# A change to a kernel

A Trainium2 kernel in Tile. Each change is traced through the code before it is run; then its result is given, and at the end why.

## The inputs

From the reference program:

~~~python
D_MODEL = 1024
BATCH = 1
SEQ = 2048
DEPTH = 1
MIX_WIDTH = D_MODEL
HG_HEADS = 4
HG_DK = 128
HG_DV = 128
HG_KEY_WIDTH = HG_HEADS * HG_DK
HG_VAL_WIDTH = HG_HEADS * HG_DV
HG_CHUNK = 64
ATT_HEADS = 8
ATT_KV_HEADS = 2
ATT_GROUP = ATT_HEADS // ATT_KV_HEADS
ATT_HD = 64
ATT_Q_WIDTH = ATT_HEADS * ATT_HD
ATT_KV_WIDTH = ATT_KV_HEADS * ATT_HD
WINDOW = 128
ATT_BLOCK = 128
HG_COLS = 2 * HG_KEY_WIDTH + 2 * HG_VAL_WIDTH
ATT_COLS = ATT_Q_WIDTH + 2 * ATT_KV_WIDTH
IN_COLS = HG_COLS + ATT_COLS
D_FF = 2816
CONV_W = 3
EPS = 1e-6
kernel_name = "hymba_hgrn2_swa_sink_convffn"
_drawn_inputs = setup_inputs
def setup_inputs(seed: int = 0) -> dict:
    key = jax.random.key(seed)
    ks = jax.random.split(key, 16)
    f32 = jnp.float32
    nrm = lambda k, shape, s: jax.random.normal(k, shape, f32) * s
    return {
        "x": jax.random.normal(ks[0], (BATCH, SEQ, D_MODEL), f32),
        "norm_mix_w": 1.0 + nrm(ks[1], (DEPTH, D_MODEL), 0.02),
        "w_in": nrm(ks[2], (DEPTH, D_MODEL, IN_COLS), D_MODEL ** -0.5),
        "b_attn": nrm(ks[3], (DEPTH, ATT_COLS), 0.02),
        "lb_logits": nrm(ks[4], (DEPTH + 1, HG_KEY_WIDTH), 0.1),
        "hg_norm_w": 1.0 + nrm(ks[5], (DEPTH, HG_DV), 0.02),
        "sinks": nrm(ks[6], (DEPTH, ATT_HEADS), 0.5),
        "w_out": nrm(ks[7], (DEPTH, MIX_WIDTH, D_MODEL), MIX_WIDTH ** -0.5),
        "norm_ffn_w": 1.0 + nrm(ks[8], (DEPTH, D_MODEL), 0.02),
        "w_gate": nrm(ks[9], (DEPTH, D_MODEL, D_FF), D_MODEL ** -0.5),
        "w_up": nrm(ks[10], (DEPTH, D_MODEL, D_FF), D_MODEL ** -0.5),
        "conv_w": nrm(ks[11], (DEPTH, CONV_W, D_FF), CONV_W ** -0.5),
        "conv_b": nrm(ks[12], (DEPTH, D_FF), 0.02),
        "w_down": nrm(ks[13], (DEPTH, D_FF, D_MODEL), D_FF ** -0.5),
        "final_norm_w": 1.0 + nrm(ks[14], (D_MODEL,), 0.02),
    }
def setup_inputs(seed=0):
    import zlib
    import numpy as np
    out = dict(_drawn_inputs(seed))
    spreads = {}
    factors = {'norm_mix_w': 2.805,
     'b_attn': 12.252,
     'hg_norm_w': 5.616,
     'sinks': 64.0,
     'norm_ffn_w': 4.266,
     'conv_b': 5.941,
     'final_norm_w': 23.56}
    for name, (base, spread) in spreads.items():
        noise = np.random.default_rng([zlib.crc32(name.encode()), seed]).standard_normal(out[name].shape)
        drawn = base * np.exp(spread * noise) if base else spread * noise
        out[name] = __import__('jax').numpy.asarray(drawn.astype(out[name].dtype))
    for name, factor in factors.items():
        out[name] = (out[name] * factor).astype(out[name].dtype)
    return out
~~~

## The kernel

This version passes the check below. Parts that the changes do not touch are left out, as marked.

~~~python
import math
from contextlib import ExitStack, contextmanager
import concourse.bass as bass
import concourse.tile as tile
from concourse import mybir
from concourse._compat import with_exitstack
F32 = mybir.dt.float32
F32R = mybir.dt.float32r
U32 = mybir.dt.uint32
I32 = mybir.dt.int32
AF = mybir.ActivationFunctionType
ALU = mybir.AluOpType
AX = mybir.AxisListType
PSUM = bass.MemoryType.PSUM
P = 128
D = 1024
KT = D // P
S = 2048
HALF = 1024
NH = S // HALF
TT = HALF // P
NB = HALF // 512
HG = 4
ATT_J = 4
HD = 64
FF = 2816
FT = FF // P
EPS = 1e-6
PIECES = [2, 2, 2, 2, 2, 1]
OPS = ["B11", "T1", "B21", "T2", "T3", "B22", "T4"]
QUADS = ["A11", "A12", "A21", "A22"]
PRODUCTS = [("P1", "A11", "B11"), ("P5", "S1", "T1"), ("P6", "S2", "T2"), ("P3", "S4", "B22"),
            ("P7", "S3", "T3"), ("P2", "A12", "B21"), ("P4", "A22", "T4")]
BEHIND = {1: {0: 1}, 2: {0: "pu", 2: "po", 5: "pot"}}
LEVELS = [1, 2, 4, 8, 16, 32, 64]
NEG = -1.0e30
UT = 7
RAW = 3
GB = 3
WARM = 12
TAIL_WARM = 7
LV = 4
ORDER = """
H0 A0 W0 H0 V0 G0 A0 H0 H0 A0 H0 H1 A0 H1 A1 G1 A1 H1 H1 A1 A1 H2 H1 H2 A2 G2 A2 H2 H2 A2 A2 H2 H3 A3 H3 H3 S A3 H3 A3 H3 A3
"""
SPLIT = (0, 4, 1, 5, 2, 6)
@with_exitstack
def hymba_layer(ctx: ExitStack, tc: tile.TileContext, a: dict, out: bass.AP):
    nc = tc.nc
    def pool(name, bufs=1, space=None, stack=ctx, **kw):
        if space is not None:
            kw["space"] = space
        return stack.enter_context(tc.tile_pool(name=name, bufs=bufs, **kw))
    cp = pool("const")
    xp = pool("x")
    wp = pool("w")
    hp = pool("h")
    sp = pool("small", bufs=2)
    sp.tile([P, 16], F32, name="pad", bufs=1)
# ... lines 60 to 62 left out
    atp = pool("atp", bufs=2, space=PSUM)
    spaces = {"mm": mmp, "hg": hgp, "at": atp}
    def ps(kind, name):
        return spaces[kind].tile([P, 512], F32, tag=kind, name=name)
    aux = ("hg", "at")
    def halves():
        return [(b, slice(b * 512, (b + 1) * 512)) for b in range(NB)]
    nmw = cp.tile([P, KT], F32, name="nmw")
    warm, eps = [t[:, i:i + 1] for t in [cp.tile([P, 2], F32, name="warm")] for i in range(2)]
    battn = cp.tile([P, 6], F32, name="battn")
    bq = cp.tile([P, ATT_J], F32, name="bq")
    hgw = cp.tile([P, 1], F32, name="hgw")
    lbm = cp.tile([P, HG], F32, name="lbm")
    nc.scalar.dma_start(nmw, a["norm_mix_w"])
    ones = cp.tile([P, P], F32, name="ones")
    nc.vector.memset(ones, 1.0)
    nc.gpsimd.memset(eps, EPS)
    ones_r = cp.tile([P, P], F32R, name="ones_r")
    nc.vector.memset(ones_r.bitcast(F32), 1.0)
    ident = cp.tile([P, P], F32, name="ident")
    nc.gpsimd.memset(ident, 1.0)
    nc.gpsimd.affine_select(out=ident, in_=ident, compare_op=ALU.is_equal, fill=0.0,
                            base=0, pattern=[[-1, P]], channel_multiplier=1)
    def without_use(bank, n, behind=None):
        with tc.issue_after(behind.ins) if behind else ExitStack():
            for _ in range(n):
                nc.tensor.matmul(bank[:, 0:P], ones, ones, start=True, stop=True)
    without_use(ps("at", "idle"), WARM)
    state = cp.tile([P, HG, P], F32, name="state")
    nc.vector.memset(state, 0.0)
    kc = cp.tile([P, 2, P], F32R, name="kcarry")
    vc = cp.tile([P, P], F32, name="vcarry")
    halo = cp.tile([P, FT, 2], F32, name="halo")
    nc.vector.memset(halo, 0.0)
    class C:
        pass
    marks = {}
    def constants():
        C.own = cp.tile([P, P], F32, name="own")
        C.ownT = cp.tile([P, P], F32, name="ownT")
        C.prevT = cp.tile([P, P], F32, name="prevT")
        for t, op, sgn in ((C.own, ALU.is_ge, 1), (C.ownT, ALU.is_ge, -1), (C.prevT, ALU.is_gt, 1)):
            nc.gpsimd.memset(t, 1.0)
            nc.gpsimd.affine_select(out=t, in_=t, compare_op=op, fill=0.0, base=0,
                                    pattern=[[-sgn, P]], channel_multiplier=sgn)
        C.lmask = {}
        for m in LEVELS[:5]:
            t = cp.tile([P, 64], F32, name=f"lmask{m}")
            nb = 64 // m
            nc.gpsimd.memset(t, 1.0)
            nc.gpsimd.affine_select(out=t, in_=t, compare_op=ALU.is_ge, fill=0.0, base=0,
                                    pattern=[[-2 * m, nb], [0, m]], channel_multiplier=1)
            nc.gpsimd.affine_select(out=t, in_=t, compare_op=ALU.is_ge, fill=0.0, base=m - 1,
                                    pattern=[[2 * m, nb], [0, m]], channel_multiplier=-1)
            C.lmask[m] = t
        C.battn, C.bq, C.hgw = battn, bq, hgw
        nc.sync.dma_start(battn, a["b_attn"])
        nc.vector.tensor_scalar(C.bq, battn[:, 0:ATT_J], 0.125, None, op0=ALU.mult)
        nc.sync.dma_start(C.hgw, a["hg_norm_w"])
        C.sinkb = cp.tile([P, ATT_J, 2], F32, name="sinkb")
        nc.sync.dma_start(C.sinkb.rearrange("p j k -> p (j k)"), a["sinks"].to_broadcast([P, 8]))
        C.nfw = cp.tile([P, KT], F32, name="nfw")
        nc.sync.dma_start(C.nfw, a["norm_ffn_w"])
        C.fnw = cp.tile([P, KT], F32, name="fnw")
        nc.sync.dma_start(C.fnw, a["final_norm_w"])
        C.cw = cp.tile([P, FT, 4], F32, name="cw")
        nc.sync.dma_start(C.cw, a["conv"])
        lbl = cp.tile([P, 2, HG], F32, name="lbl")
        nc.sync.dma_start(lbl, a["lb_logits"])
        nc.vector.tensor_tensor(lbm, lbl[:, 0], lbl[:, 1], op=ALU.max)
        lbe = cp.tile([P, 2, HG], F32, name="lbe")
        nc.vector.tensor_tensor(lbe, lbl, lbm.unsqueeze(1).to_broadcast([P, 2, HG]), op=ALU.subtract)
        nc.scalar.activation(lbe, lbe, AF.Exp)
        nc.vector.tensor_tensor(lbm, lbe[:, 0], lbe[:, 1], op=ALU.add)
        nc.vector.reciprocal(lbm, lbm)
        C.lb = cp.tile([P, HG], F32, name="lb")
        nc.vector.tensor_tensor(C.lb, lbe[:, 0], lbm, op=ALU.mult)
        C.omlb = cp.tile([P, HG], F32, name="omlb")
        nc.vector.tensor_scalar(C.omlb, C.lb, -1.0, 1.0, op0=ALU.mult, op1=ALU.add)
    def rsqrt(ss, n, scale, keep=None, table=False):
        ms = sp.tile([P, n], F32, tag=f"ms{n}", name="ms")
        nc.vector.tensor_scalar(ms, ss, -0.5 * scale, -0.5 * EPS, op0=ALU.mult, op1=ALU.add)
        y = sp.tile([P, n], F32, tag=f"y{n}{keep}", name="y")
# ... lines 146 to 151 left out
        t = sp.tile([P, n], F32, tag=f"t{n}", name="t")
# ... lines 153 to 157 left out
    def raw4(src):
        t = wp.tile([P, D], F32, tag="raw", name="raw", bufs=RAW)
        if src is not None:
            nc.sync.dma_start(t, src)
        return t
    def prep(src, slots=False):
        raw = raw4(src)
        hi, lo = [hp.tile([P, D], F32R, tag="m", name=f"w{t}", bufs=KT) if slots else
                  wp.tile([P, D], F32R, tag=t, name=f"w{t}", bufs=2) for t in ("hi", "lo")]
        nc.scalar.copy(hi, raw)
        nc.vector.tensor_tensor(lo, raw, hi.bitcast(F32), op=ALU.subtract)
        return hi, lo
    def unit(src, X, name, order=range(KT), kind="mm", then={}, behind={}, in_turn=False):
        hi, lo = src if isinstance(src, tuple) else prep(src)
        o = [ps(aux[b] if kind == "aux" else kind, f"{name}{b}") for b in range(NB)]
        order, mark = list(order), None
        for both in [[h] for h in halves()] if in_turn else [halves()]:
            for i, kt in enumerate(order):
                if i in then:
                    then[i]()
                wh, wl = hi[:, kt * P:(kt + 1) * P], lo[:, kt * P:(kt + 1) * P]
                xh, xl = X[kt]
                if i in behind:
                    mark = marks[behind[i]].ins
                with tc.issue_after(mark) if mark else ExitStack():
                    for w, x, f, l in ((wh, xh, kt == order[0], False), (wh, xl, False, False),
                                       (wl, xh, False, kt == order[-1])):
                        for b, bs in both:
                            marks["unit"] = nc.tensor.matmul(o[b], w, x[:, bs], start=f, stop=l)
        return o
    def new_x():
        return (xp.tile([P, HALF], F32R, tag="xh", name="XH", bufs=KT),
                xp.tile([P, HALF], F32R, tag="xl", name="XL", bufs=KT))
    def split(src, w=None, eng=None, dst=None):
        h, l = dst or new_x()
        if w is None:
            nc.scalar.copy(h, src)
            (eng or nc.vector).tensor_tensor(l, src, h.bitcast(F32), op=ALU.subtract)
        else:
            nc.scalar.activation(h, src, AF.Identity, scale=w)
            nc.vector.scalar_tensor_tensor(l, src, w, h.bitcast(F32), op0=ALU.mult, op1=ALU.subtract)
        return h, l
    class Stats:
        def __init__(self, acc, sq=None, k=0):
            self.acc, self.sq, self.k, self.last = acc, sq, k, None
        def halves(self):
            n = self.acc.shape[-1] // 2
            return [Stats(self.acc[:, i * n:(i + 1) * n], self.sq, self.k) for i in range(2)]
        def square(self, src):
            t = self.acc if self.k == 0 else self.sq()[:, 0:src.shape[-1]] if self.sq else src
            r = nc.scalar.activation(t, src, AF.Square)
            self.k += 1
            if self.k > 1:
                self.last = nc.vector.tensor_tensor(self.acc, self.acc, t, op=ALU.add)
            return r
        def add(self, src, apart=False):
            if apart:
                t = self.sq()[:, 0:src.shape[-1]]
                nc.scalar.activation(t, src, AF.Square)
                return t
            self.square(src)
            return self.last
        def inverse(self, keep, last=None):
            n = self.acc.shape[-1]
            nt = n // P
            st = ps("hg", "pst")
            for src in (self.acc, last):
                if src is not None:
                    for c in range(nt):
                        marks["pst"] = nc.tensor.matmul(st[:, c:c + 1], src[:, c * P:(c + 1) * P], ones[:, 0:1],
                                                        start=src is self.acc and (c == 0 or last is None),
                                                        stop=last is None or src is last,
                                                        skip_group_check=last is not None)
            if last is not None:
                without_use(ps("at", "idle"), TAIL_WARM, marks["pst"])
            rs = self.rs = rsqrt(st[:, 0:nt], nt, 1.0 / D, keep, last is not None)
            dg = self.acc
            return nc.vector.tensor_tensor(dg.rearrange("p (c t) -> p c t", t=P),
                                    ident.unsqueeze(1).to_broadcast([P, nt, P]),
                                    rs.unsqueeze(2).to_broadcast([P, nt, P]), op=ALU.mult)
        def column(self):
            n = self.acc.shape[-1]
            rs = self.rs = sp.tile([P, n // P], F32, tag="rs", name="rs")
            row = dp.tile([1, n], F32, name="row")
            nc.sync.dma_start(row, self.acc[0:1])
            nc.sync.dma_start(rs, row.rearrange("o (c t) -> (o t) c", t=P))
        def everywhere(self, part, kinds):
            n = self.acc.shape[-1]
            for b in range(n // 512):
                a = self.acc[:, b * 512:(b + 1) * 512]
                s = ps(kinds[b % 2], "psum")
                marks["psum"] = nc.tensor.matmul(s, ones, a, start=True, stop=True)
                y, t = part("y"), part("t")
                nc.scalar.activation(y, s, AF.Abs_reciprocal_sqrt, scale=1.0 / D, bias=eps)
                nc.vector.tensor_scalar(a, s, -0.5 / D, -0.5 * EPS, op0=ALU.mult, op1=ALU.add)
                nc.scalar.activation(t, y, AF.Square)
                nc.vector.tensor_tensor(t, t, a, op=ALU.mult)
                nc.vector.scalar_tensor_tensor(a, t, 1.5, y, op0=ALU.add, op1=ALU.mult)
        def spread(self, bank=None):
            n = self.acc.shape[-1]
            w = min(n, 512)
            for b in range(n // w):
                pb = ps(aux[b % 2 if bank is None else bank], "pinv")[:, 0:w]
                marks["pinv"] = nc.tensor.matmul(pb, ones, self.acc[:, b * w:(b + 1) * w], start=True, stop=True)
                if bank is not None:
                    return pb
                nc.scalar.copy(self.acc[:, b * w:(b + 1) * w], pb)
    def inv_tile():
        return xp.tile([P, HALF], F32, tag="inv", name="invb", bufs=1)
    def slot(name):
        return hp.tile([P, HALF], F32, tag="m", name=name, bufs=KT)
    def load(hf, X, stage):
        st = Stats(inv_tile())
        for kt in range(KT):
            x = stage()
            X.append(new_x())
            nc.sync.dma_start(x, a["xT"][kt, :, hf * HALF:(hf + 1) * HALF])
            split(x, nmw[:, kt:kt + 1], dst=X[kt])
            st.add(x)
            yield st
    def cut(h, l, src, c):
        r = nc.scalar.copy(h[:, c], src[:, c])
        nc.vector.tensor_tensor(l[:, c], src[:, c], h[:, c].bitcast(F32), op=ALU.subtract)
        return r
    def head(X):
        st = Stats(inv_tile())
        raw = [raw4(None) for _ in range(3)]
        W = [tuple(wp.tile([P, D], F32R, tag=t, name=f"w{t}", bufs=2) for t in ("hi", "lo")) for _ in range(2)]
# ... lines 286 to 301 left out
        def turn(f, *args):
            with tc.issue_after(on_act[-1].ins) if on_act else ExitStack():
                on_act.append(f(*args))
        def tile_of_x(kt):
            X.append(new_x())
            for c in [h for _, h in halves()] if kt == 0 else [slice(0, HALF)]:
                turn(split_w, xt[kt][:, c], nmw[:, kt:kt + 1], [t[:, c] for t in X[kt]])
        def split_w(src, w, dst):
            h, l = dst
            r = nc.scalar.activation(h, src, AF.Identity, scale=w)
            nc.vector.scalar_tensor_tensor(l, src, w, h.bitcast(F32), op0=ALU.mult, op1=ALU.subtract)
            return r
        def step(u, kt):
            hi, lo = [t[:, kt * P:(kt + 1) * P] for t in W[u]]
            xh, xl = X[kt]
            with tc.issue_after(on_pe[-1].ins) if on_pe else ExitStack():
                for w, x, f, l in ((hi, xh, kt == 0, False), (hi, xl, False, False), (lo, xh, False, kt == KT - 1)):
                    for b, bs in halves():
                        r = nc.tensor.matmul(o[u][b], w, x[:, bs], start=f, stop=l)
                on_pe.append(r)
# ... lines 322 to 339 left out
        F = tuple(hp.tile([P, D], F32R, tag="m", name=f"w{t}", bufs=KT) for t in ("hi", "lo"))
# ... lines 341 to 346 left out
        with tc.issue_after(on_pe[-1].ins):
            st.everywhere(lambda name: slot(name)[:, 0:512], aux)
            st.column()
        with tc.issue_after(marks["psum"].ins):
            f0 = unit(F, X, "f", kind="aux")
        return o, st.acc, st.rs, f0, summed
    def first_unit(X, i, then={}, kind="mm"):
        return unit(a["w_att"][ATT_J + i], X, "kv", kind=kind, then=then)
    def rows(kv):
        return slice(kv * HD, (kv + 1) * HD)
    def att_keys(hf, kv, invb, p):
        KS = p.tile([P, 2, P + HALF], F32R, name="KS")
        V = p.tile([P, 1 + TT, P], F32, name="V")
# ... lines 360 to 362 left out
        kT, vT = [p.tile([P, HALF], F32, tag="t4", name=n, bufs=2) for n in ("kT", "vT")]
        for jj, dst in ((ATT_J, kT), (ATT_J + 1, vT)):
            o = kv[jj - ATT_J]
            for b, bs in halves():
                nc.vector.tensor_tensor(dst[:, bs], o[b], invb[:, bs], op=ALU.mult)
                nc.scalar.activation(dst[:, bs], dst[:, bs], AF.Identity, bias=C.battn[:, jj:jj + 1])
        for kv in range(2):
            r, other = rows(kv), rows(1 - kv)
            nc.scalar.copy(KS[r, kv, P:], kT[r])
            nc.vector.tensor_tensor(KS[other, kv, P:], kT[r], KS[r, kv, P:].bitcast(F32), op=ALU.subtract)
        for b in range(NB):
            pv = ps("at", "pv")
            for i in range(4):
                t0 = (b * 4 + i) * P
                nc.tensor.transpose(pv[:, i * P:(i + 1) * P], vT[:, t0:t0 + P], ident)
            nc.scalar.copy(V[:, 1 + 4 * b:5 + 4 * b].rearrange("p a b -> p (a b)"), pv)
        if hf + 1 < NH:
            nc.vector.tensor_copy(kc, KS[:, :, HALF:HALF + P])
            nc.vector.tensor_copy(vc, V[:, TT])
        return KS, V
    def attend(hf, j, X, invb, KS, V, mix, p):
        o = unit(a["w_att"][j], X, "q")
        qT = slot(f"att{j}")
        for b, bs in halves():
            nc.vector.scalar_tensor_tensor(qT[:, bs], o[b], 0.125, invb[:, bs], op0=ALU.mult, op1=ALU.mult)
            nc.scalar.activation(qT[:, bs], qT[:, bs], AF.Identity, bias=C.bq[:, j:j + 1])
        yield
        scs = []
        for g in range(NB):
            sc = p.tile([P, 2, 4, P], F32, tag="sc", name="sc", bufs=2)
            gs = slice(g * 512, (g + 1) * 512)
            for kv in range(2):
                r, other = rows(kv), rows(1 - kv)
                qh, ql = [p.tile([P, 512], F32R, tag="pp", name=n, bufs=4) for n in ("qh", "ql")]
                nc.scalar.copy(qh[r], qT[r, gs])
                nc.scalar.copy(qh[other], qT[r, gs])
                nc.vector.tensor_tensor(ql[r], qT[r, gs], qh[r].bitcast(F32), op=ALU.subtract)
                nc.scalar.copy(ql[other], ql[r].bitcast(F32))
                for i0 in (0, 2):
                    pb = ps("at", "psc")
                    first = hf == 0 and g == 0 and i0 == 0
                    for i in range(2):
                        n = g * 4 + i0 + i
                        w0 = 1 if first and i == 0 else 0
                        o = pb[:, i * 256 + w0 * P:(i + 1) * 256]
                        ks = slice((n + w0) * P, (n + 2) * P)
                        for t, qx in enumerate((qh, ql)):
                            nc.tensor.matmul(o, qx[:, (i0 + i) * P:(i0 + i + 1) * P], KS[:, kv, ks],
                                             start=t == 0, stop=t == 1)
                    pv = pb.rearrange("p (i w k) -> p i w k", i=2, w=2)
                    dst = sc[:, kv, i0:i0 + 2]
                    if first:
                        nc.vector.memset(dst[:, 0], NEG)
                        nc.scalar.copy(dst[:, 1], pv[:, 1, 0])
                    else:
                        nc.scalar.copy(dst, pv[:, :, 0])
                    nc.vector.copy_predicated(
                        dst, C.own.bitcast(U32).unsqueeze(1).to_broadcast([P, 2, P]), pv[:, :, 1])
            m = p.tile([P, 2, 4], F32, tag="mx", name="m", bufs=2)
            nc.vector.tensor_reduce(m.rearrange("p a b -> p (a b)"),
                                    sc.rearrange("p a b c -> p (a b) c"), axis=AX.X, op=ALU.max)
            sk = C.sinkb[:, j].unsqueeze(2).to_broadcast([P, 2, 4])
            nc.vector.tensor_tensor(m, m, sk, op=ALU.max)
            es = p.tile([P, 2, 4], F32, tag="es", name="es", bufs=2)
            nc.vector.tensor_tensor(es, sk, m, op=ALU.subtract)
            nc.vector.tensor_scalar(m, m, -1.0, None, op0=ALU.mult)
            den = p.tile([P, 2, 4], F32, tag="den", name="den", bufs=2)
# ... lines 430 to 435 left out
            nc.vector.reciprocal(den, den)
            nc.vector.tensor_tensor(sc, sc, den.unsqueeze(3).to_broadcast([P, 2, 4, P]), op=ALU.mult)
            scs.append(sc)
        yield
        for g, sc in enumerate(scs):
            pm = []
            for kv in range(2):
                pm.append([p.tile([P, 4, P], F32, tag="pp", name=n, bufs=4) for n in ("po", "pp")])
                pt = ps("at", "ppt")
                for i in range(4):
                    nc.tensor.transpose(pt[:, i * P:(i + 1) * P], sc[:, kv, i], ident)
                ptv = pt.rearrange("p (i q) -> p i q", i=4)
                for dst, mk in zip(pm[kv], (C.ownT, C.prevT)):
                    nc.vector.tensor_tensor(dst, ptv, mk.unsqueeze(1).to_broadcast([P, 4, P]), op=ALU.mult)
            oT = ps("at", "poT")
            first = None
            for i in (3, 2, 1, 0):
                n = g * 4 + i
                noprev = hf == 0 and n == 0
                for prev in (0,) if noprev else (1, 0):
                    for kv in (1, 0):
                        r = rows(kv)
                        with tc.issue_after(first) if first else ExitStack():
                            mm = nc.tensor.matmul(oT[r, i * P:(i + 1) * P], V[:, n + 1 - prev, r], pm[kv][prev][:, i],
                                                  start=noprev or prev == 1, stop=prev == 0)
                        first = first or mm.ins
            gs = slice(g * 512, (g + 1) * 512)
            if j < ATT_J - 1:
                nc.scalar.copy(qT[:, gs], oT)
                mix[4 + j] = qT
            else:
                if g == 0:
                    mix[4 + j] = new_x()
                h, l = mix[4 + j]
                nc.scalar.copy(h[:, gs], oT)
                nc.vector.tensor_tensor(l[:, gs], oT, h[:, gs].bitcast(F32), op=ALU.subtract)
            yield
    def hgrn(hf, h, X, invb, vs, WG, mix, p, fu=None):
        fu = fu or unit(a["w_f"][h], X, "f")
        f = p.tile([P, HALF], F32, tag="f", name="f", bufs=1)
        for b, bs in halves():
            nc.vector.tensor_tensor(f[:, bs], fu[b], invb[:, bs], op=ALU.mult)
            nc.scalar.activation(f[:, bs], f[:, bs], AF.Sigmoid)
        qu = unit(a["w_q"][h], X, "hq")
        q = slot(f"hg{h}")
        for b, bs in halves():
            nc.vector.scalar_tensor_tensor(q[:, bs], qu[b], 128.0 ** -0.5, invb[:, bs], op0=ALU.mult, op1=ALU.mult)
        nc.vector.tensor_scalar(f, f, C.omlb[:, h:h + 1], C.lb[:, h:h + 1], op0=ALU.mult, op1=ALU.add)
        yield
        QK = p.tile([P, 2, HALF], F32, tag="QK", name="QK", bufs=1)
        Q, K = QK[:, 0], QK[:, 1]
        nc.vector.tensor_scalar(K, f, -1.0, 1.0, op0=ALU.mult, op1=ALU.add)
        nc.vector.tensor_tensor(Q, q, f, op=ALU.mult)
        ST = p.tile([P, TT, P], F32, tag="t4", name="ST", bufs=2)
        def summed_products(x, y):
            d = p.tile([P, 2, 512], F32, tag="G", name="dd", bufs=GB)[:, 0]
            both = p.tile([P, 2, 512], F32R, tag="G", name="dh", bufs=GB)
            hi, lo = both[:, 0], both[:, 1]
            nc.vector.tensor_tensor(d, x, y, op=ALU.mult)
            nc.scalar.copy(hi, d)
            nc.vector.tensor_tensor(lo, d, hi.bitcast(F32), op=ALU.subtract)
            o = ps("hg", "pdiag")
            nc.tensor.matmul(o, ones_r, hi, start=True, stop=False)
            marks[1] = nc.tensor.matmul(o, ones_r, lo, start=False, stop=True)
            return o
        for b, bs in halves():
            pd = summed_products(q[:, bs], K[:, bs])
            nc.vector.tensor_tensor(ST[:, 4 * b:4 * b + 4], pd.rearrange("p (i t) -> p i t", i=4),
                                    ident.unsqueeze(1).to_broadcast([P, 4, P]), op=ALU.mult)
        def gate():
            gu = unit(WG.get(h, a["w_g"][h]), X, "g")
            for b, bs in halves():
                nc.vector.tensor_tensor(q[:, bs], gu[b], invb[:, bs], op=ALU.mult)
                nc.scalar.activation(gu[b], q[:, bs], AF.Sigmoid)
                nc.vector.tensor_tensor(q[:, bs], q[:, bs], gu[b], op=ALU.mult)
        if h == HG - 1:
            gate()
            yield
        F, left = f, None
        R = TT // 2
        def place(m, pl):
            plv = pl.rearrange("p (r b c m) -> p r b c m", r=R, c=2, m=m)
            moved, odd = [p.tile([P, R, 64], F32, tag="lv", name=n, bufs=LV) for n in ("moved", "odd")]
            nc.scalar.copy(moved.rearrange("p r (b m) -> p r b m", m=m), plv[:, :, :, 1])
            nc.scalar.dma_start(odd[0:P - m], moved[m:P])
            STv = ST.rearrange("p (c r) (b w m) -> p c r b w m", c=2, w=2, m=m)
            mk = C.lmask[m].bitcast(U32).rearrange("p (b m) -> p b m", m=m)
            mk = mk.unsqueeze(1).to_broadcast([P, R, 64 // m, m])
            nc.vector.copy_predicated(STv[:, 0, :, :, 1], mk, plv[:, :, :, 0])
            r = slice(0, P - m)
            ov = odd[r].rearrange("p r (b m) -> p r b m", m=m)
            return lambda: nc.vector.copy_predicated(STv[r, 1, :, :, 1], mk[r], ov)
        for m in LEVELS:
            nb = HALF // (2 * m)
            nbc = 64 // m
            Fv = F.rearrange("p (b w) -> p b w", w=2)
            part, step = QK.ap[0], QK.ap[-1][0]
            own = bass.AP(QK.tensor, QK.offset + m * step, [part, [(HALF - m) * step, 2], [2 * m * step, nb], [step, m]])
            far = bass.AP(QK.tensor, QK.offset + m * step, [part, [(HALF - m) * step, 2], [2 * m * step, nb // 2],
                                                           [R * P * step, 2], [step, m]])
            if m > 1:
                G = p.tile([P, 2, HALF // 2], F32, tag="G", name="G", bufs=GB)
                nc.scalar.copy(G.rearrange("p t (b c m) -> p t b c m", c=2, m=m), far)
                pl = ps("hg", "plev")
                if m == 32:
                    for c in range(TT):
                        for b in range(2):
                            x = slice(c % R * P + b * 64 + c // R * m, c % R * P + b * 64 + c // R * m + m)
                            nc.tensor.matmul(pl[2 * b * m:2 * b * m + m, c * m:(c + 1) * m], G[:, 1, x], G[:, 0, x],
                                             start=True, stop=True)
                else:
                    for r in range(R):
                        x = slice(r * P, (r + 1) * P)
                        marks[m] = nc.tensor.matmul(pl[:, x], G[:, 1, x], G[:, 0, x], start=True, stop=True)
            else:
                pl = summed_products(Q.rearrange("p (b w) -> p b w", w=2)[:, :, 1], K.rearrange("p (b w) -> p b w", w=2)[:, :, 0])
            done = nc.vector.tensor_tensor(own, own, Fv.rearrange("p b w -> p w b").unsqueeze(3).to_broadcast([P, 2, nb, m]),
                                           op=ALU.mult)
            if left:
                with tc.issue_after(done.ins):
                    left()
                left = None
            if m < 64:
                nc.vector.tensor_tensor(Fv[:, :, 0], Fv[:, :, 0], Fv[:, :, 1], op=ALU.mult)
                F = Fv[:, :, 0]
            else:
                F = sp.tile([P, nb], F32, tag="F", name="F")
                nc.vector.tensor_tensor(F, Fv[:, :, 0], Fv[:, :, 1], op=ALU.mult)
            if m == 1:
                nc.vector.copy_predicated(ST.rearrange("p c (b w) -> p c b w", w=2)[:, :, :, 1],
                                          C.lmask[1].bitcast(U32).unsqueeze(1).to_broadcast([P, TT, 64]),
                                          pl.rearrange("p (c b) -> p c b", c=TT))
            elif m < 32:
                left = place(m, pl)
            elif m == 32:
                for s0 in range(0, P, 2 * m):
                    nc.scalar.copy(ST[s0:s0 + m, :, s0 + m:s0 + 2 * m],
                                   pl[s0:s0 + m, 0:TT * m].rearrange("p (c m) -> p c m", c=TT))
            else:
                for c in range(2):
                    nc.scalar.copy(ST[0:m, c * R:(c + 1) * R, m:],
                                   pl[c * m:(c + 1) * m].rearrange("p (r c m) -> p r c m", c=2, m=m)[:, :, c])
        yield
        v = vs[h]
        Kn = p.tile([P, TT, P], F32, tag="t4", name="Kn", bufs=2)
        for b in range(NB):
            pk = ps("hg", "pkn")
            for i in range(4):
                c = slice((b * 4 + i) * P, (b * 4 + i + 1) * P)
                nc.tensor.transpose(pk[:, i * P:(i + 1) * P], K[:, c], ident)
            nc.scalar.copy(Kn[:, 4 * b:4 * b + 4].rearrange("p a b -> p (a b)"), pk)
        if h == 0:
            p.tile([P, 16], F32, name="pad", bufs=1)
        SS = p.tile([P, TT, P], F32, tag="SS", name="SS", bufs=1)
        for b in range(NB):
            pu = ps("hg", "pu")
            for i in range(4):
                c = 4 * b + i
                marks["pu"] = nc.tensor.matmul(pu[:, i * P:(i + 1) * P], Kn[:, c], v[:, c], start=True, stop=True)
            for i in range(4):
                c = 4 * b + i
# ... lines 597 to 604 left out
        on = p.tile([P, TT, P], F32, tag="t4", name="on", bufs=2)
        ss = p.tile([P, TT], F32, tag="ss", name="ss", bufs=2)
        po = [ps("hg", "po") for _ in range(NB)]
        for c in range(TT):
            cs = slice(c * P, (c + 1) * P)
            prev = state[:, h] if c == 0 else SS[:, c - 1]
            o = po[c // 4][:, c % 4 * P:(c % 4 + 1) * P]
            nc.tensor.matmul(o, ST[:, c], v[:, c], start=True, stop=False)
            marks["po"] = nc.tensor.matmul(o, Q[:, cs], prev, start=False, stop=True)
        for c in range(TT):
            nc.scalar.activation(on[:, c], po[c // 4][:, c % 4 * P:(c % 4 + 1) * P], AF.Square,
                                 accum_out=ss[:, c:c + 1])
        rs = rsqrt(ss, TT, 1.0 / P)
        if h == HG - 1:
            mix[h] = new_x()
        else:
            mix[h] = g
        for b, bs in halves():
            nc.vector.tensor_tensor(on[:, 4 * b:4 * b + 4], po[b].rearrange("p (i t) -> p i t", i=4),
                                    rs[:, 4 * b:4 * b + 4].unsqueeze(2).to_broadcast([P, 4, P]), op=ALU.mult)
        for b, bs in halves():
            pt = ps("hg", "pot")
            for i in range(4):
                marks["pot"] = nc.tensor.transpose(pt[:, i * P:(i + 1) * P], on[:, 4 * b + i], ident)
            nc.vector.scalar_tensor_tensor(g[:, bs], pt, C.hgw, g[:, bs], op0=ALU.mult, op1=ALU.mult)
            if h == HG - 1:
                hi, lo = mix[h]
                nc.scalar.copy(hi[:, bs], g[:, bs])
                nc.vector.tensor_tensor(lo[:, bs], g[:, bs], hi[:, bs].bitcast(F32), op=ALU.subtract)
        nc.vector.tensor_copy(state[:, h], SS[:, TT - 1])
        yield
    def project_v(hf, parts, X, rs, p):
        v = p.tile([P, HG, TT, P], F32, name="v")
        for tt in range(TT):
            o = ps("mm", "pvv")
            t = slice(tt * P, (tt + 1) * P)
            for kt in range(KT):
                hi, lo = parts[kt // 2]
                xh, xl = X[kt]
                c = slice((kt % 2) * 512, (kt % 2 + 1) * 512)
                nc.tensor.matmul(o, xh[:, t], hi[:, c], start=kt == 0, stop=False)
                nc.tensor.matmul(o, xl[:, t], hi[:, c], start=False, stop=False)
                nc.tensor.matmul(o, xh[:, t], lo[:, c], start=False, stop=kt == KT - 1)
            nc.scalar.activation(v[:, :, tt], o.rearrange("p (h d) -> p h d", h=HG), AF.Identity,
                                 scale=rs[:, tt:tt + 1])
        return [v[:, h] for h in range(HG)]
    def split_into(h, l, src, eng=None):
        return (nc.scalar.copy(h, src),
                (eng or nc.vector).tensor_tensor(l, src, h.bitcast(F32), op=ALU.subtract))
    @contextmanager
    def behind(*instructions):
        with ExitStack() as st:
            for i in instructions:
                st.enter_context(tc.issue_after(i.ins))
            yield
    class Operands:
        def __init__(self, p):
            self.p, self.t = p, {}
        def get(self, op, i):
            if (op, i // 2) not in self.t:
                if op in ("B11", "T1", "B21"):
                    pl, tags, n = self.p, ("xh2", "xl2"), 6
                else:
                    pl, tags, n = xp, ("xh", "xl"), KT
                self.t[op, i // 2] = [pl.tile([P, 2, 512], F32R, tag=t, name=op, bufs=n) for t in tags]
            h, l = self.t[op, i // 2]
            return h[:, i % 2], l[:, i % 2]
    def out_proj(hf, M, p):
        order = [0, 4, 1, 5, 2, 6, 7, 3]
        lo, hi = slice(0, 512), slice(512, HALF)
        acc = inv_tile()
        st = Stats(acc)
        sts = [Stats(acc[:, bs], lambda: p.tile([P, 512], F32, tag="ut", name="sq", bufs=UT)) for _, bs in halves()]
# ... lines 678 to 680 left out
        W = [prep(a["w_out"][d], d > 1) for d in range(4)]
# ... lines 682 to 684 left out
        for d, part in parts:
# ... lines 686 to 689 left out
            if d == KT - 2:
                W += [prep(a["w_out"][k]) for k in (d, d + 1)]
                first = prep_pair(a["w_gate"][0], a["w_gate"][1],
                                  lambda n: p.tile([P, D], F32R, tag="ga", name=n, bufs=2),
                                  lambda n: p.tile([P, 512], F32, tag="ut", name=n, bufs=UT))
# ... lines 695 to 697 left out
            if len(part) == 6:
                for b, bs in halves():
                    nc.vector.tensor_tensor(t[:, bs], t[:, bs], o[b], op=ALU.add)
                continue
            k = kept[d] = dp.tile([P, HALF], F32, name=f"keep{hf}{d}")
            u = v[d - 4] if d >= 4 else None
            w = [t[:, bs] if d < KT - 1 else p.tile([P, 512], F32, tag="ut", name="v7", bufs=UT) for _, bs in halves()]
            sums = []
            for b, bs in halves():
                added = nc.vector.tensor_tensor(t[:, bs], t[:, bs], o[b], op=ALU.add)
                if b == 0:
# ... lines 709 to 718 left out
            if d < 4:
                split_into(*ops.get("B11", d), t[:, lo])
                t1 = p.tile([P, 512], F32, tag="ut", name="t1", bufs=UT)
# ... lines 722 to 735 left out
        def leftovers(copied):
            with behind(copied, *last):
                for f in sums:
                    added = f()
            with behind(added):
                first["rest"]()
                nc.vector.tensor_tensor(w[0], w[0], u[:, lo], op=ALU.subtract)
                for i in range(4):
                    marks = split_into(*ops.get("T4", i), w[0] if i == 3 else v[4 + i][:, lo])
            return marks
        return kept, ops, st, first, leftovers
    def prep_pair(src1, src2, home=None, ut=None):
        r1, r2 = raw4(src1), raw4(src2)
        lo, hi = slice(0, 512), slice(512, D)
        def ring():
            return (wp.tile([P, D], F32R, tag="hi", name="whi", bufs=2),
                    wp.tile([P, D], F32R, tag="lo", name="wlo", bufs=2))
        def m(name, shape=[P, D], dt=F32R):
            return hp.tile(shape, dt, tag="m", name=name, bufs=KT)
        A = None if home else ring()
# ... lines 756 to 759 left out
        else:
            S = m("S", [P, D], F32)
            S1, S2, S4 = S[:, lo], S[:, hi], r1[:, hi]
        B = Sh, Sl = [(home or m)(n) for n in ("Sh", "Sl")]
# ... lines 764 to 772 left out
        if not A:
            A = ring()
            split_into(*A, r1)
        R = ring()
        dd = m("S4", [P, 2, 512])
        def rest():
            split_into(*R, r2)
            split_into(dd[:, 0], dd[:, 1], S4)
# ... lines 781 to 785 left out
    def pair_unit(W, ops, p, evac, then={}, behind_first=None):
        before = []
        def prod(o, w, t, more=False):
            with behind(*before) if behind_first else ExitStack():
                before[:] = [product(o, w, t, more)]
        def product(o, w, t, more):
            wh, wl = W[w]
            then.pop(w, lambda: None)()
            for i in range(4):
                xh, xl = ops.get(t, i)
                ws = slice(i * P, (i + 1) * P)
                nc.tensor.matmul(o, wh[:, ws], xh, start=i == 0 and not more, stop=False, skip_group_check=more)
                nc.tensor.matmul(o, wh[:, ws], xl, start=False, stop=False, skip_group_check=more)
                r = nc.tensor.matmul(o, wl[:, ws], xh, start=False, stop=i == 3, skip_group_check=more)
            return r
        def out(o, name):
            t = p.tile([P, 512], F32, tag="ut", name=name, bufs=UT)
            copied[:] = [nc.scalar.copy(t, o)]
            return t
        copied = []
        X = ps("mm", "X")
# ... lines 807 to 810 left out
        Z = ps("at", "Z")
        prod(Z, "A12", "B21")
        evac(0, 0, Z, s1)
        if behind_first:
            Y = ps("hg", "Y")
# ... lines 816 to 824 left out
            X = ps("mm", "X")
# ... lines 826 to 830 left out
        Y = ps("hg", "Y")
# ... lines 832 to 840 left out
    def gate_up(hf, ops, hs, nxt, last, p):
        acts = {op: [dp.tile([P, n, 512], F32, name=f"act{hf}{op}{i}") for i, n in enumerate(PIECES)] for op in OPS}
        lo, hi = slice(0, 512), slice(512, HALF)
        invb = hs.acc
        def ring(name):
            return p.tile([P, 512], F32, tag="ut", name=name, bufs=UT)
        srcs = [w[2 * pr:2 * pr + 2] for pr in range(FT // 2) for w in (a["w_gate"], a["w_up"])]
        for pr in range(FT // 2):
            f0 = 2 * pr
            W, nxt = nxt, None
            ga = [p.tile([P, HALF + 64], F32, tag="ga", name="ga", bufs=2)[:, 0:2 + HALF] for _ in range(2)]
            def gate(i, j, x, y):
                dst = ga[i][:, 2 + j * 512:2 + (j + 1) * 512]
                iv = invb[:, j * 512:(j + 1) * 512]
                if y is not None:
                    nc.vector.tensor_tensor(dst, x, y, op=ALU.add)
                    x = dst
                later.append(lambda: nc.vector.tensor_tensor(dst, x, iv, op=ALU.mult))
                if pr:
                    flush()
            def flush():
                while later:
                    later.pop(0)()
# ... lines 864 to 866 left out
                def behind_first(copied):
                    nonlocal nxt
                    with behind(*last(copied)):
                        nxt = prep_pair(srcs[1][0], srcs[1][1])
# ... lines 871 to 888 left out
            def up(i, j, x, y):
                dst = ys[i][:, j * 512:(j + 1) * 512]
                if y is not None:
                    nc.vector.tensor_tensor(y, x, y, op=ALU.add)
                    x = y
                nc.vector.tensor_tensor(dst, x, dst, op=ALU.mult)
            W = nxt
# ... lines 896 to 913 left out
    def down(hf, kept, acts, p):
        lo, hi = slice(0, 512), slice(512, HALF)
        final = hf + 1 == NH
        NP = len(PIECES)
        def ring(name):
            return p.tile([P, 512], F32, tag="ut", name=name, bufs=UT)
        todo = [(name, w, t, j) for name, w, t in PRODUCTS for j in range(NP)]
        S = {}
        def w_raw(q, j, home=(p, "xl2", 6)):
            pl, tag, n = home
            t = pl.tile([P, PIECES[j], 512], F32, tag=tag, name="wr", bufs=n)
            nc.sync.dma_start(t, a["w_down"][QUADS.index(q), :, 2 * j:2 * j + PIECES[j]])
            return t
        def w_op(w, j):
            if w == "S1":
                r1, r2 = w_raw("A21", j), w_raw("A22", j)
                t = S[j] = p.tile([P, PIECES[j], 512], F32, tag="xh2", name="S", bufs=6)
# ... lines 931 to 943 left out
        def prep_piece(k):
            name, w, op, j = todo[k]
            raw = wp.tile([P, PIECES[j], 512], F32, tag="raw", name="raw", bufs=RAW)
# ... lines 947 to 956 left out
            for t, (pl, tags, n) in zip((raw, src), homes):
                h, l = [pl.tile([P, PIECES[j], 512], F32R, tag=g, name=g + "d", bufs=n) for g in tags]
# ... lines 959 to 962 left out
        def load_h():
            for d in range(KT):
                t = slot(f"h{d}")
                nc.sync.dma_start(t, kept[d])
                hh.append(t)
        def weigh(d, bs):
            t = hh[d][:, bs]
            return nc.scalar.activation(t, t, AF.Identity, scale=C.fnw[:, d:d + 1])
        def add(t, o):
            nc.vector.tensor_tensor(t, t, o, op=ALU.add)
        def done(st, d, bs):
            st.add(hh[d][:, bs])
            weigh(d, bs)
        def product(k, o, d, cols=slice(0, 512)):
            name, _, _, j = todo[k]
            (ah, al), (wh, wl) = ready[k]
            more = name not in ("P1", "P2", "P5")
            n = PIECES[j]
            c = slice(d * P, (d + 1) * P)
            for i in range(n):
                f, l = j == 0 and i == 0 and not more, j + 1 == NP and i + 1 == n
                nc.tensor.matmul(o, wh[:, i, c], ah[:, i, cols], start=f, stop=False, skip_group_check=more)
                nc.tensor.matmul(o, wh[:, i, c], al[:, i, cols], start=False, stop=False, skip_group_check=more)
                nc.tensor.matmul(o, wl[:, i, c], ah[:, i, cols], start=False, stop=l, skip_group_check=more)
        ready = {k: prep_piece(k) for k in range(2)}
        load_h()
        X, xs, acc = [], None, None
        end = len(todo) - NP
        for k, (name, _, _, j) in enumerate(todo):
            if k + 2 < len(todo):
                ready[k + 2] = prep_piece(k + 2)
            if j == 0:
# ... lines 995 to 1000 left out
                if name == "P3":
                    acc = inv_tile() if final else wp.tile([P, HALF], F32, tag="raw", name="sums", bufs=RAW)
                    s1, s2 = [Stats(acc[:, bs], lambda: p.tile([P, 512], F32, tag="ut", name="fsq", bufs=UT))
                              for bs in (lo, hi)]
                if name == "P2" and not final:
                    stage = iter(("xh2", "xl2") * (KT // 2))
                    loading = load(hf + 1, X, lambda: p.tile([P, HALF], F32, tag=next(stage), name="x", bufs=6))
# ... lines 1008 to 1070 left out
    def finish(hf, hh, st, bs, queues, inv=None):
        for d in range(KT):
            t = hh[d][:, bs]
            nc.vector.tensor_tensor(t, t, st.acc if inv is None else inv, op=ALU.mult)
            queues[d % len(queues)].dma_start(out[d, :, hf * HALF + bs.start:hf * HALF + bs.stop], t)
    X = []
    *nxt, summed = X, *head(X)
    for hf in range(NH):
        X, kv, invb, rs, f0 = nxt
        with ExitStack() as st:
            p = pool(f"mix{hf}", stack=st, reuse_waits="tile")
            KS, V = att_keys(hf, kv, invb, p)
            mix = [None] * KT
            vs = []
            M, WG = {}, {}
# ... lines 1086 to 1113 left out
    def cols(w, idx):
        t = w[:, idx].reshape(KT, P, len(idx))
        return t.transpose(1, 0, 2).reshape(P, -1)
# ... lines 1117 to 1150 left out
def kernel(**inputs):
# ... lines 1152 to 1156 left out
    aps = {k[3:]: nc.dram_tensor(k, v.shape, mybir.dt.from_np(v.dtype), kind="ExternalInput").ap()
           for k, v in arrays.items()}
    out = nc.dram_tensor("out", (KT, P, S), F32, kind="ExternalOutput").ap()
# ... lines 1160 to 1164 left out
~~~

## The check

Each version is built for the chip and then run in the instruction-level simulator with its race detector on. The run must end, and the outputs must be finite and agree with the reference within bounds. A version can fail by a data race, a semaphore race, a deadlock, NaN or inf, wrong values, a read of memory that it has not written, or a refusal by the build. The simulator fills memory that was never written with NaN and refuses most reads of bytes that still belong to an earlier tile. Tile gives a tile its slot at its first write; tiles of one tag take their slots in the order in which the code first writes them, while other ready work may be reordered; a deadlock over slots is found when the kernel is built.

## Change 1, to the kernel above

~~~diff
--- before.py
+++ after.py
@@ -107,14 +107,17 @@
                                     pattern=[[-sgn, P]], channel_multiplier=sgn)
         C.lmask = {}
         for m in LEVELS[:5]:
-            t = cp.tile([P, 64], F32, name=f"lmask{m}")
+            t = cp.tile([P, 64], F32, tag="mask64", name="mask64", bufs=1)
             nb = 64 // m
             nc.gpsimd.memset(t, 1.0)
             nc.gpsimd.affine_select(out=t, in_=t, compare_op=ALU.is_ge, fill=0.0, base=0,
                                     pattern=[[-2 * m, nb], [0, m]], channel_multiplier=1)
             nc.gpsimd.affine_select(out=t, in_=t, compare_op=ALU.is_ge, fill=0.0, base=m - 1,
                                     pattern=[[2 * m, nb], [0, m]], channel_multiplier=-1)
-            C.lmask[m] = t
+            C.lmask[m] = cp.tile([P, 16], F32, name=f"lmask{m}")
+            nc.vector.tensor_reduce(C.lmask[m], t.rearrange("p (i t) -> p t i", i=4), axis=AX.X, op=ALU.add)
+        C.ident = cp.tile([P, 32], F32, name="ident32")
+        nc.vector.tensor_reduce(C.ident, ident.rearrange("p (i t) -> p t i", i=4), axis=AX.X, op=ALU.add)
         C.battn, C.bq, C.hgw = battn, bq, hgw
         nc.sync.dma_start(battn, a["b_attn"])
         nc.vector.tensor_scalar(C.bq, battn[:, 0:ATT_J], 0.125, None, op0=ALU.mult)
@@ -487,21 +490,18 @@
         nc.vector.tensor_scalar(K, f, -1.0, 1.0, op0=ALU.mult, op1=ALU.add)
         nc.vector.tensor_tensor(Q, q, f, op=ALU.mult)
         ST = p.tile([P, TT, P], F32, tag="t4", name="ST", bufs=2)
-        def summed_products(x, y):
-            d = p.tile([P, 2, 512], F32, tag="G", name="dd", bufs=GB)[:, 0]
-            both = p.tile([P, 2, 512], F32R, tag="G", name="dh", bufs=GB)
-            hi, lo = both[:, 0], both[:, 1]
+        for i in range(32, P, 32):
+            nc.gpsimd.memset(ST[i:i + 32, :, 0:i], 0.0)
+        strip = p.tile([P, TT, 32], F32, tag="strip", name="strip")
+        def summed_products(x, y, n):
+            d = p.tile([P, HALF], F32, tag="G", name="dd", bufs=GB)[:, 0:TT * 4 * n]
             nc.vector.tensor_tensor(d, x, y, op=ALU.mult)
-            nc.scalar.copy(hi, d)
-            nc.vector.tensor_tensor(lo, d, hi.bitcast(F32), op=ALU.subtract)
-            o = ps("hg", "pdiag")
-            nc.tensor.matmul(o, ones_r, hi, start=True, stop=False)
-            marks[1] = nc.tensor.matmul(o, ones_r, lo, start=False, stop=True)
+            o = ps("hg", "pdiag")[:, 0:TT * n].rearrange("p (c n) -> p c n", n=n)
+            for i in range(4):
+                marks[1] = nc.tensor.matmul(o[i * 32:i * 32 + 32], ones[:, 0:32],
+                                            d.rearrange("p (c i n) -> p c i n", i=4, n=n)[:, :, i], start=True, stop=True)
             return o
-        for b, bs in halves():
-            pd = summed_products(q[:, bs], K[:, bs])
-            nc.vector.tensor_tensor(ST[:, 4 * b:4 * b + 4], pd.rearrange("p (i t) -> p i t", i=4),
-                                    ident.unsqueeze(1).to_broadcast([P, 4, P]), op=ALU.mult)
+        nc.vector.tensor_tensor(strip, summed_products(q, K, 32), C.ident.unsqueeze(1).to_broadcast([P, TT, 32]), op=ALU.mult)
         def gate():
             gu = unit(WG.get(h, a["w_g"][h]), X, "g")
             for b, bs in halves():
@@ -514,13 +514,13 @@
         F, left = f, None
         R = TT // 2
         def place(m, pl):
-            plv = pl.rearrange("p (r b c m) -> p r b c m", r=R, c=2, m=m)
-            moved, odd = [p.tile([P, R, 64], F32, tag="lv", name=n, bufs=LV) for n in ("moved", "odd")]
+            plv = pl[:, 0:R * 32].rearrange("p (r b c m) -> p r b c m", r=R, c=2, m=m)
+            moved, odd = [p.tile([P, R, 16], F32, tag="lv", name=n, bufs=LV) for n in ("moved", "odd")]
             nc.scalar.copy(moved.rearrange("p r (b m) -> p r b m", m=m), plv[:, :, :, 1])
             nc.scalar.dma_start(odd[0:P - m], moved[m:P])
-            STv = ST.rearrange("p (c r) (b w m) -> p c r b w m", c=2, w=2, m=m)
+            STv = strip.rearrange("p (c r) (b w m) -> p c r b w m", c=2, w=2, m=m)
             mk = C.lmask[m].bitcast(U32).rearrange("p (b m) -> p b m", m=m)
-            mk = mk.unsqueeze(1).to_broadcast([P, R, 64 // m, m])
+            mk = mk.unsqueeze(1).to_broadcast([P, R, 16 // m, m])
             nc.vector.copy_predicated(STv[:, 0, :, :, 1], mk, plv[:, :, :, 0])
             r = slice(0, P - m)
             ov = odd[r].rearrange("p r (b m) -> p r b m", m=m)
@@ -543,18 +543,29 @@
                             x = slice(c % R * P + b * 64 + c // R * m, c % R * P + b * 64 + c // R * m + m)
                             nc.tensor.matmul(pl[2 * b * m:2 * b * m + m, c * m:(c + 1) * m], G[:, 1, x], G[:, 0, x],
                                              start=True, stop=True)
+                elif m < 32:
+                    for r in range(R):
+                        for i in range(0, P, 32):
+                            x = slice(r * P + i, r * P + i + 32)
+                            marks[m] = nc.tensor.matmul(pl[i:i + 32, r * 32:(r + 1) * 32], G[:, 1, x], G[:, 0, x],
+                                                        start=True, stop=True)
                 else:
                     for r in range(R):
-                        x = slice(r * P, (r + 1) * P)
-                        marks[m] = nc.tensor.matmul(pl[:, x], G[:, 1, x], G[:, 0, x], start=True, stop=True)
+                        for i in range(2):
+                            x = slice(r * P + i * m, r * P + i * m + m)
+                            marks[m] = nc.tensor.matmul(pl[i * m:i * m + m, r * m:(r + 1) * m], G[:, 1, x], G[:, 0, x],
+                                                        start=True, stop=True)
             else:
-                pl = summed_products(Q.rearrange("p (b w) -> p b w", w=2)[:, :, 1], K.rearrange("p (b w) -> p b w", w=2)[:, :, 0])
+                pl = summed_products(Q.rearrange("p (b w) -> p b w", w=2)[:, :, 1], K.rearrange("p (b w) -> p b w", w=2)[:, :, 0], 16)
             done = nc.vector.tensor_tensor(own, own, Fv.rearrange("p b w -> p w b").unsqueeze(3).to_broadcast([P, 2, nb, m]),
                                            op=ALU.mult)
             if left:
                 with tc.issue_after(done.ins):
                     left()
                 left = None
+                if m == 32:
+                    for i in range(0, P, 32):
+                        nc.scalar.copy(ST[i:i + 32, :, i:i + 32], strip[i:i + 32])
             if m < 64:
                 nc.vector.tensor_tensor(Fv[:, :, 0], Fv[:, :, 0], Fv[:, :, 1], op=ALU.mult)
                 F = Fv[:, :, 0]
@@ -562,9 +573,8 @@
                 F = sp.tile([P, nb], F32, tag="F", name="F")
                 nc.vector.tensor_tensor(F, Fv[:, :, 0], Fv[:, :, 1], op=ALU.mult)
             if m == 1:
-                nc.vector.copy_predicated(ST.rearrange("p c (b w) -> p c b w", w=2)[:, :, :, 1],
-                                          C.lmask[1].bitcast(U32).unsqueeze(1).to_broadcast([P, TT, 64]),
-                                          pl.rearrange("p (c b) -> p c b", c=TT))
+                nc.vector.copy_predicated(strip.rearrange("p c (b w) -> p c b w", w=2)[:, :, :, 1],
+                                          C.lmask[1].bitcast(U32).unsqueeze(1).to_broadcast([P, TT, 16]), pl)
             elif m < 32:
                 left = place(m, pl)
             elif m == 32:
@@ -573,8 +583,7 @@
                                    pl[s0:s0 + m, 0:TT * m].rearrange("p (c m) -> p c m", c=TT))
             else:
                 for c in range(2):
-                    nc.scalar.copy(ST[0:m, c * R:(c + 1) * R, m:],
-                                   pl[c * m:(c + 1) * m].rearrange("p (r c m) -> p r c m", c=2, m=m)[:, :, c])
+                    nc.scalar.copy(ST[0:m, c * R:(c + 1) * R, m:], pl[c * m:(c + 1) * m, 0:R * m].rearrange("p (r m) -> p r m", m=m))
         yield
         v = vs[h]
         Kn = p.tile([P, TT, P], F32, tag="t4", name="Kn", bufs=2)
~~~

### Trace

1. Hunks in order.
- `constants`: `t` becomes one slot, tag `mask64`, bufs=1. `C.lmask[m]` becomes [P,16], reduced from `t`. New `C.ident` [P,32].
- Diagonal: `ST` gets three GpSimd memsets; new `strip` [P,8,32]. `summed_products` now makes one `G` tile, one `hg` bank and four F32 matmuls into 32-partition groups.
- `place`: `moved`/`odd` shrink to [P,4,16]; the target is `strip`.
- Levels 2..16: 32x32 matmuls. Level 64: 64x64 matmuls. Level 1: `summed_products(..., 16)`.
- After the last `left()`, at m=32, four ScalarE copies go from `strip` into `ST`.
- The m=1 predicated copy targets `strip`; the m=64 copy reads `pl[..., 0:R*m]`.

2. Does one `mask64` slot hold through five trips? In each trip GpSimd does the memset and two selects, VectorE reads `t` in the reduce, and the next `t` is first written by the next memset. The last reader of the old `t` is that reduce, which precedes the next memset in code order. Trip 2 waits for the reduce of trip 1, and that reduce depends only on GpSimd work already issued. No cycle forms.

3. Are the reduced masks the right ones? In the old mask, row p is 1 in column b*m+j where 2mb <= p <= 2mb+m-1. `"p (i t) -> p t i"` with i=4 gives t=16, so column 16i+t folds onto t, and b = i*(16/m)+b'.
- m=1, p=34: b=17, column 17, i=1, t=1. In its quadrant p is 2, and 2 = 2*1.
- m=4, p=72: b=9, columns 36..39, i=2, t=4..7, so b'=1; p%32 = 8 = 2*4*1.
- m=16, p=100: b=3, columns 48..63, i=3, t=0..15.

Each row has ones in a single i, so the sum is 0.0 or 1.0, and 1.0 bitcast to U32 is nonzero. `C.ident` likewise folds to a one at p%32.

4. `summed_products(q, K, 32)`: `d[:, 0:8*4*32]` is 1024 wide and matches q and K. The `G` tile is 4096 bytes, as [P,2,512] F32 was. For i=0, the rhs `"p (c i n)"[:, :, 0]` is [P,8,32], the lhsT is [P,32], and the output is partitions 0..31 by 8x32 = 256 columns, within one bank. For i=3 the output is partitions 96..127. Row p of group i then holds the sum for token c*128+32i+n, and the product with `C.ident` keeps n = p%32, the diagonal. All of `strip`, [P,8,32], is written here first.

5. Is an output start at partition 96 legal? The Trainium skill on TensorE puts the column tile at the output's start partition, which may be 0/32/64/96, and describes composed 4x4 tiling. Both inputs start at partition 0 with K=128, so there is a single row tile. The PSUM page's collision between row tiles therefore does not arise. Each matmul has `start=True, stop=True`; the flag clears bits but not data, per bank and quadrant, so later column ranges in a quadrant leave earlier results readable. Operands are F32 on both sides, so the removed hi/lo split costs no precision.

6. `summed_products(..., 16)`: Q's odd and K's even tokens are 512 wide, `d[:, 0:512]`. Group i takes pairs 16i..16i+15 of each chunk. `pl` is [P,8,16], the mask broadcast is [P,8,16], and `strip` `"p c (b w) -> p c b w"[..., 1]` is [P,8,16]. Row p%32 = 2b takes column 2b+1. That is the level-1 entry.

7. Levels 2..16. In `G`, the column is b*2m + c*m + j, with c choosing chunk r or r+4; 32 columns hold 16/m blocks. With m=4, r=0, i=32: x = 32..63, output `pl[32:64, 0:32]`. For r=3, i=96: x = 480..511, output `pl[96:128, 96:128]`. All 128 rows and columns 0..127 are written, which is what `pl[:, 0:R*32]` reads. For c=0, K rows sit at their own partitions, and the mask selects them. For c=1, K token 2mb+j sits at partition 2mb+m+j; the DMA `odd[0:P-m], moved[m:P]` lifts it by m. A masked p and p+m lie in one 2m block, hence in one quadrant, so the folded columns agree. Reads of `odd` stop at P-m, exactly the rows written.

8. Level 64: nb//2 = 4, so `G` column = r*128 + c*64 + j. With i=0, r=0: x=0..63 goes to `pl[0:64, 0:64]`; i=1, r=3: x=448..511 goes to `pl[64:128, 192:256]`. The copy reads `pl[c*64:.., 0:256]` as (r m) into `ST[0:64, c*4:.., 64:]`. Rows and chunks agree. The dropped off-diagonal products were never read.

9. Is every element of `ST` written before `ST[:, c]` is a stationary operand? Rows 0..31: 0..31 strip, 32..63 level 32, 64..127 level 64. Rows 32..63: 0..31 memset, 32..63 strip, rest level 64. Rows 64..95: 0..63 memset, 64..95 strip, 96..127 level 32. Rows 96..127: 0..95 memset, rest strip. The cover is complete, with no overlaps.

10. Are the strip copies late enough? `left` from m=16 runs in trip m=32 under `if left:`, and the copies follow it inside the same `if`. Levels 2, 4 and 8 were flushed in trips 4, 8 and 16. Every access is to Tile tiles, so the read after write on `strip` is tracked.

11. Slots. `strip` has the pool's bufs=1. For h<3 there is no yield between its first write and its last read; for h=3 one yield intervenes, but no later head follows in that half. `ST`'s first write stays ahead of `Kn` and `on` in tag `t4`, and the GpSimd memset waits only on releases from earlier code. `G` takes fewer tiles than before and `hg` one bank fewer. `strip` adds 1024 bytes; `lv` falls from 4x1024 to 4x256, so space shrinks.

12. `marks[1]`, used through `BEHIND`, is still set by a matmul, now the last group's. Every write of it precedes the level loop's end, as the old one did. The lines calling `BEHIND` and the pool for `hg` are left out, and no guess is made at them.

13. GpSimd touches only `ST` in SBUF and the masks, never PSUM. The VectorE operations in the new lines have at most one PSUM input: `strip` from `o` with `C.ident`, and the predicated copies from `pl`.

14. Weighing: no step left a fault standing. The riskiest new access is the read of all of `ST` after its full-width initial product was removed; the memset loop `ST[i:i+32, :, 0:i]` with the four strip copies closes it. A smaller risk is the builder's handling of output partition 96, which the Trainium skill allows. The forecast is a pass.

Verdict before the run: it passes the check (chance of passing: 84 in 100).

### Result

The version passed the check. It also gave the right result on a Trainium2 chip.

## Why change 1 passed

A near version read memory that it had not written, or went out of bounds:

~~~text
RuntimeError: Attempt to read data for psum tensor plev_652 (id: 19) accessed memory that's potentially conflicting with
  - pdiag_635 (line 66, id: 17)
~~~

From that version to this one (the hunks that bear on the fault; 6 others are left out):

~~~diff
--- before.py
+++ after.py
@@ -515,11 +515,11 @@
         R = TT // 2
         def place(m, pl):
-            plv = pl.rearrange("p (r b c m) -> p r b c m", r=R, c=2, m=m)
-            moved, odd = [p.tile([P, R, 64], F32, tag="lv", name=n, bufs=LV) for n in ("moved", "odd")]
+            plv = pl[:, 0:R * 32].rearrange("p (r b c m) -> p r b c m", r=R, c=2, m=m)
+            moved, odd = [p.tile([P, R, 16], F32, tag="lv", name=n, bufs=LV) for n in ("moved", "odd")]
             nc.scalar.copy(moved.rearrange("p r (b m) -> p r b m", m=m), plv[:, :, :, 1])
             nc.scalar.dma_start(odd[0:P - m], moved[m:P])
-            STv = ST.rearrange("p (c r) (b w m) -> p c r b w m", c=2, w=2, m=m)
+            STv = strip.rearrange("p (c r) (b w m) -> p c r b w m", c=2, w=2, m=m)
             mk = C.lmask[m].bitcast(U32).rearrange("p (b m) -> p b m", m=m)
-            mk = mk.unsqueeze(1).to_broadcast([P, R, 64 // m, m])
+            mk = mk.unsqueeze(1).to_broadcast([P, R, 16 // m, m])
             nc.vector.copy_predicated(STv[:, 0, :, :, 1], mk, plv[:, :, :, 0])
             r = slice(0, P - m)
@@ -544,12 +544,18 @@
                             nc.tensor.matmul(pl[2 * b * m:2 * b * m + m, c * m:(c + 1) * m], G[:, 1, x], G[:, 0, x],
                                              start=True, stop=True)
+                elif m < 32:
+                    for r in range(R):
+                        for i in range(0, P, 32):
+                            x = slice(r * P + i, r * P + i + 32)
+                            marks[m] = nc.tensor.matmul(pl[i:i + 32, r * 32:(r + 1) * 32], G[:, 1, x], G[:, 0, x],
+                                                        start=True, stop=True)
                 else:
-                    n = 32 if m < 32 else P
                     for r in range(R):
-                        for i in range(0, P, n):
-                            x = slice(r * P + i, r * P + i + n)
-                            marks[m] = nc.tensor.matmul(pl[i:i + n, x], G[:, 1, x], G[:, 0, x], start=True, stop=True)
+                        for i in range(2):
+                            x = slice(r * P + i * m, r * P + i * m + m)
+                            marks[m] = nc.tensor.matmul(pl[i * m:i * m + m, r * m:(r + 1) * m], G[:, 1, x], G[:, 0, x],
+                                                        start=True, stop=True)
             else:
-                pl = summed_products(Q.rearrange("p (b w) -> p b w", w=2)[:, :, 1], K.rearrange("p (b w) -> p b w", w=2)[:, :, 0])
+                pl = summed_products(Q.rearrange("p (b w) -> p b w", w=2)[:, :, 1], K.rearrange("p (b w) -> p b w", w=2)[:, :, 0], 16)
             done = nc.vector.tensor_tensor(own, own, Fv.rearrange("p b w -> p w b").unsqueeze(3).to_broadcast([P, 2, nb, m]),
                                            op=ALU.mult)
~~~

The place most easily broken is the read in `place`. At levels 2 to 16 only four 32x32 diagonal products are computed for each r, which holds the pair of chunks r and r + 4, yet `place` reads its bank across all 128 partitions.

It holds because the products are packed. `pl[i:i + 32, r * 32:(r + 1) * 32]` for i = 0, 32, 64, 96 and r = 0 to 3 writes every partition of columns 0 to 127, and `plv = pl[:, 0:R * 32]` reads exactly those.

The near version wrote `pl[i:i + n, x]` with `n = 32`. Each partition then got 32 of every 128 columns, 128 of 512 in all, while `plv = pl.rearrange(...)` read all 512. The mask would have discarded the rest, but the instruction still reads it. The message names a `plev` read meeting bytes of an earlier `pdiag`, likely left in the same `hg` bank. It does not name the level; its level 64 used `n = P` and was fully written.

The deciding rule, a refusal to read bytes that still belong to an earlier tile, comes from the check's text and the message. The kernel before the change wrote `pl[:, x]` over all 128 partitions, which covered the full read.

The trace in hindsight. The forecast was right. Step 7 decided it: it worked out x = 32..63 and 480..511 and concluded that all 128 rows of columns 0..127 are written, which is what `place` reads. Step 8 did the same for level 64, and step 9 for `ST`. 

Step 14 ranked the `ST` read as riskiest, while the near version broke at the `pl` read closed in step 7. Step 12 leaves the code that uses `BEHIND` open, since it is left out, and the pass shows no fault there. The pass also settles, for the builder, the output start at partition 96; the chip run gave the right result with it.

To carry over. When a change computes only some blocks of a PSUM tile, check that the written rows and columns cover everything later instructions read, including values a mask then throws away.
